# A change to a kernel

A Trainium2 kernel in Tile. Each change is traced through the code before it is run; then its result is given, and at the end why.

## The reference

~~~python
import jax, jax.numpy as jnp
from jax import lax
import numpy as np
D_MODEL = 1024
BATCH = 1
SEQ = 1024
DEPTH = 2
N_MIXERS = 2
CONV_WIDTH = 31
POOL_WINDOWS = (2, 4, 8, 16)
N_POOL_GROUPS = len(POOL_WINDOWS)
POOL_GROUP_DIM = D_MODEL // N_POOL_GROUPS
D_FF = ((8 * D_MODEL // 3 + 255) // 256) * 256
N_ADA = 6
EPS = 1e-6
N_CONV_LAYERS = (DEPTH + 1) // 2
N_POOL_LAYERS = DEPTH // 2
kernel_name = "hybrid_conformer_conv_multiscale_pool_trunk"
def rms_norm(x, g):
    xf = x.astype(jnp.float32)
    y = xf * lax.rsqrt(jnp.mean(xf * xf, axis=-1, keepdims=True) + EPS)
    return (y * g.astype(jnp.float32)).astype(x.dtype)
def layer_norm(x, g, b):
    xf = x.astype(jnp.float32)
    mu = jnp.mean(xf, axis=-1, keepdims=True)
    var = jnp.mean(jnp.square(xf - mu), axis=-1, keepdims=True)
    y = (xf - mu) * lax.rsqrt(var + EPS)
    return (y * g.astype(jnp.float32) + b.astype(jnp.float32)).astype(x.dtype)
def modulate(h, shift, scale):
    return h * (1.0 + scale[:, None, :]) + shift[:, None, :]
def conformer_conv(h, w1, b1, w_dw, b_dw, ln_g, ln_b, w2, b2):
    u = h @ w1 + b1
    a, g = jnp.split(u, 2, axis=-1)
    u = a * jax.nn.sigmoid(g)
    u = lax.conv_general_dilated(
        u, w_dw[:, None, :].astype(u.dtype),
        window_strides=(1,), padding=[(CONV_WIDTH - 1, 0)],
        dimension_numbers=("NWC", "WIO", "NWC"),
        feature_group_count=D_MODEL) + b_dw
    u = jax.nn.silu(layer_norm(u, ln_g, ln_b))
    return u @ w2 + b2
def multiscale_pool(h, w_grp, ls):
    B, S, D = h.shape
    hf = h.astype(jnp.float32).reshape(B, S, N_POOL_GROUPS, POOL_GROUP_DIM)
    cs = jnp.cumsum(hf, axis=1)
    cs = jnp.concatenate([jnp.zeros_like(cs[:, :1]), cs], axis=1)
    t = jnp.arange(S)
    pooled = []
    for gi, w in enumerate(POOL_WINDOWS):
        lo = jnp.maximum(t + 1 - w, 0)
        win_sum = cs[:, t + 1, gi] - cs[:, lo, gi]
        cnt = (t + 1 - lo).astype(jnp.float32)
        pooled.append(win_sum / cnt[None, :, None])
    pooled = jnp.stack(pooled, axis=2)
    mixed = (pooled - hf).astype(h.dtype)
    y = jnp.einsum("bsgc,gcd->bsgd", mixed, w_grp).reshape(B, S, D)
    return y * ls
def swiglu_ffn(h, w_gate, w_up, w_down):
    return (jax.nn.silu(h @ w_gate) * (h @ w_up)) @ w_down
def setup_inputs(seed: int = 0) -> dict:
    key = jax.random.key(seed)
    ks = iter(jax.random.split(key, 32))
    D, F = D_MODEL, D_FF
    nrm = lambda shape, s: jax.random.normal(next(ks), shape, jnp.float32) * s
    return {
        "x": nrm((BATCH, SEQ, D), 1.0),
        "c": nrm((BATCH, D), 1.0),
        "ada_w": nrm((DEPTH, D, N_ADA * D), 0.5 * D ** -0.5),
        "ada_b": nrm((DEPTH, N_ADA * D), 0.01),
        "norm_mix_g": 1.0 + nrm((DEPTH, D), 0.02),
        "norm_ffn_g": 1.0 + nrm((DEPTH, D), 0.02),
        "conv_w1": nrm((N_CONV_LAYERS, D, 2 * D), D ** -0.5),
        "conv_b1": nrm((N_CONV_LAYERS, 2 * D), 0.01),
        "conv_wdw": nrm((N_CONV_LAYERS, CONV_WIDTH, D), CONV_WIDTH ** -0.5),
        "conv_bdw": nrm((N_CONV_LAYERS, D), 0.01),
        "conv_ln_g": 1.0 + nrm((N_CONV_LAYERS, D), 0.02),
        "conv_ln_b": nrm((N_CONV_LAYERS, D), 0.01),
        "conv_w2": nrm((N_CONV_LAYERS, D, D), D ** -0.5),
        "conv_b2": nrm((N_CONV_LAYERS, D), 0.01),
        "pool_w": nrm((N_POOL_LAYERS, N_POOL_GROUPS, POOL_GROUP_DIM, POOL_GROUP_DIM), POOL_GROUP_DIM ** -0.5),
        "pool_ls": 1.0 + nrm((N_POOL_LAYERS, D), 0.02),
        "ffn_w_gate": nrm((DEPTH, D, F), D ** -0.5),
        "ffn_w_up": nrm((DEPTH, D, F), D ** -0.5),
        "ffn_w_down": nrm((DEPTH, F, D), F ** -0.5),
        "final_g": 1.0 + nrm((D,), 0.02),
    }
def reference(x, c, ada_w, ada_b, norm_mix_g, norm_ffn_g,
              conv_w1, conv_b1, conv_wdw, conv_bdw, conv_ln_g, conv_ln_b,
              conv_w2, conv_b2, pool_w, pool_ls,
              ffn_w_gate, ffn_w_up, ffn_w_down, final_g):
    c_act = jax.nn.silu(c)
    for i in range(DEPTH):
        mod = c_act @ ada_w[i] + ada_b[i]
        sh_m, sc_m, g_m, sh_f, sc_f, g_f = jnp.split(mod, N_ADA, axis=-1)
        h = modulate(rms_norm(x, norm_mix_g[i]), sh_m, sc_m)
        j = i // N_MIXERS
        if i % N_MIXERS == 0:
            y = conformer_conv(h, conv_w1[j], conv_b1[j], conv_wdw[j], conv_bdw[j],
                               conv_ln_g[j], conv_ln_b[j], conv_w2[j], conv_b2[j])
        else:
            y = multiscale_pool(h, pool_w[j], pool_ls[j])
        x = x + (1.0 + g_m)[:, None, :] * y
        h = modulate(rms_norm(x, norm_ffn_g[i]), sh_f, sc_f)
        y = swiglu_ffn(h, ffn_w_gate[i], ffn_w_up[i], ffn_w_down[i])
        x = x + (1.0 + g_f)[:, None, :] * y
    return rms_norm(x, final_g)
_drawn_inputs = setup_inputs
def setup_inputs(seed=0):
    import zlib
    import numpy as np
    out = dict(_drawn_inputs(seed))
    spreads = {}
    factors = {'ada_b': 2.817,
     'norm_mix_g': 3.078,
     'norm_ffn_g': 2.879,
     'conv_b1': 8.0,
     'conv_bdw': 5.308,
     'conv_ln_g': 3.871,
     'conv_ln_b': 8.0,
     'conv_b2': 5.964,
     'pool_ls': 4.758,
     'final_g': 2.836}
    for name, (base, spread) in spreads.items():
        noise = np.random.default_rng([zlib.crc32(name.encode()), seed]).standard_normal(out[name].shape)
        drawn = base * np.exp(spread * noise) if base else spread * noise
        out[name] = __import__('jax').numpy.asarray(drawn.astype(out[name].dtype))
    for name, factor in factors.items():
        out[name] = (out[name] * factor).astype(out[name].dtype)
    return out
~~~

## The kernel

This version passes the check below. Parts that the changes do not touch are left out, as marked.

~~~python
import math
from contextlib import ExitStack, contextmanager
import concourse.bass as bass
import concourse.tile as tile
from concourse import mybir
from concourse.masks import make_identity
from concourse._compat import with_exitstack
F32 = mybir.dt.float32
F32R = mybir.dt.float32r
I32 = mybir.dt.int32
AF = mybir.ActivationFunctionType
ALU = mybir.AluOpType
MUL, ADD, SUB = ALU.mult, ALU.add, ALU.subtract
P = 128
D = 1024
S = 1024
KT = D // P
F = 2816
NF = F // P
# ... lines 20 to 23 left out
PHALO = max(WINDOWS) - 1
# ... lines 25 to 46 left out
LATER = 300
# ... lines 48 to 54 left out
WHOLE = 6
# ... lines 56 to 59 left out
MADE_AHEAD = 3
OUT_AT = 5
DELAY = {"stats": 2.75, "spread": 1.5}
DELAY_FIRST = {"stats": 2.75, "spread": 2.6}
# ... lines 64 to 70 stand in the diff
for _name, _w in (
    ("ada_b", DEPTH * 6 * KT), ("norm_mix_g", DEPTH * KT), ("norm_ffn_g", DEPTH * KT),
    ("conv_b1", 2 * KT), ("conv_bdw", KT), ("conv_ln_g", KT), ("conv_ln_b", KT), ("conv_b2", KT),
    ("c", KT), ("pool_ls", KT), ("final_g", KT),
# ... lines 75 to 79 left out
class Chunk:
    def __init__(self, i):
        self.i = i
        self.t0, self.n = CHUNKS[i]
        self.width = HALO + self.n
        self.made = 0
# ... lines 86 to 90 left out
class Engine:
    def __init__(self, eng, key, clock, prices, order):
        self.eng, self.key, self.clock, self.prices, self.order = eng, key, clock, prices, order
        self.spent = 0.0
# ... lines 95 to 108 left out
def trunk(ctx, tc, xT, c, vec, ada, adan, w1, w2, wgu, wdn, wdp, wdq, wpl, wph, out):
# ... lines 110 to 112 left out
    V_ = Engine(nc.vector, "V", clock, PRICES["V"], lambda i: order(i))
    G_ = Engine(nc.gpsimd, "G", clock, PRICES["G"], lambda i: order(i))
    S_ = Engine(nc.scalar, "S", clock, PRICES["S"], lambda i: order(i))
# ... lines 116 to 118 left out
    behind = [False]
    edge = mybir.DependencyInfo(mybir.DependencyClass.NoSync, mybir.DependencyReason.DATA)
    def matmul(out, lhsT, rhs, start, stop, **kw):
        n = out.shape[-1]
        clock["PE"] += n / 2400 * (1 if rhs.dtype == F32R else 4) + fixed[0]
        last_mm[0] = nc.tensor.matmul(out, lhsT, rhs, start=start, stop=stop, **kw).ins.name
    def order(ins):
        if behind[0] and last_mm[0] is not None:
            tc.add_manual_dep(ins.ins, last_mm[0], edge, reason="behind the products")
# ... lines 128 to 133 left out
    def load_next(dst, src):
        d = nc.sync.dma_start(dst, src)
        if last_load[0] is not None:
            tc.add_manual_dep(d.ins, last_load[0], edge, reason="loads in order")
# ... lines 138 to 147 left out
    tmp = ctx.enter_context(tc.tile_pool(name="tmp", bufs=2))
# ... lines 149 to 160 left out
        behind[0] = not at_once
        before = {k: engines[k].spent for k in "VG"}
        with tc.high_priority(offset=0 if at_once else -LATER):
            moved = t.step(e)
        behind[0] = False
# ... lines 166 to 188 left out
    class Task:
        def __init__(self, gen, urgent=False, at=None, delay=None):
            self.delay = delay
            self.gen, self.done, self.urgent, self.until, self.mark = gen, False, urgent, 0.0, None
            tasks.insert(0 if urgent else len(tasks) if at is None else at, self)
        def step(self, e):
            if e != "V" or self.done or clock["PE"] < self.until and not forced[0]:
                return False
            try:
                if self.mark is None:
                    self.mark = clock["PE"] - V_.spent
                said = next(self.gen)
                if said == "wait":
                    return False
                if said in LOAD:
                    self.until = clock["PE"] + LOAD[said]
                    if said == "mean":
                        self.mark = None
                elif said is not None:
                    self.until = (self.mark + V_.spent if self.urgent else max(clock["V"], clock["S"])) + (self.delay or (DELAY if self.urgent or not lax[0] else DELAY_BEHIND))[said]
                    self.mark = None
            except StopIteration:
                self.done = True
                tasks.remove(self)
            return True
    chunks = A, B = [Chunk(0), Chunk(1)]
    TMPW = max(n for _, n in CHUNKS)
    def slot(ch, name, dt=F32R):
        return slots.tile([P, ch.n], dt, tag=f"s{ch.i}", name=nm(name))
    def wslot(ch, name, dt=F32, first=0, n=0):
# ... lines 219 to 230 left out
    def output(name, spread):
        if spread:
            alt[0] += 1
            if alt[0] % 4 == 0:
                return spare_bank(name)
        return bank(name)
    def temp(n, name="t", bufs=0):
        t = tmp.tile([P, TMPW], F32, tag=name if bufs else "t", name=nm(name), bufs=bufs or 4)
        return t[:, :n]
# ... lines 240 to 258 left out
    S_.activation(tmp.tile([P, 16], F32, tag="col0", name="first_act", bufs=1)[:, 0:1], ones[:, 0:1], AF.Silu)
# ... lines 260 to 275 left out
    scale_m, scale_f, gate_m, gate_f = (gains[:, i] for i in range(4))
    uhalo = spent["halos"][:, : KT * HALO].rearrange("p (k m) -> p k m", k=KT)
    phalo = uhalo[:, :, :PHALO]
    st = {}
    def ada_dot(w, l, j, k):
        b = (l * 6 + j) * KT + k
        V_.scalar_tensor_tensor(w, w, 1.0, cact, op0=MUL, op1=MUL, accum_out=mod[:, b : b + 1])
# ... lines 283 to 315 left out
        elif j in (2, 5):
# ... lines 317 to 320 left out
    Q = D // 4
    def ada_columns(js):
# ... lines 323 to 325 left out
        rows, done = None, iter(())
        for i, (j, k) in enumerate(todo):
            if i % ADA_BUFS == 0:
# ... lines 329 to 332 left out
                if rows is not None:
                    done, rows = columns_done(j - 1, rows, acc[:, Q : Q + KT]), None
# ... lines 335 to 341 left out
            if k == KT - 1:
                rows = tmp.tile([P, Q], F32, tag="rows", name=nm("rows"), bufs=1)
                S_.copy(rows, acc[:, :Q])
                if hold[0] is not None:
                    tc.add_manual_dep(S_.last.ins, st["silu"], edge, reason="behind the gate")
# ... lines 347 to 362 left out
    def copied(ins):
        copies.append(ins)
        if hold[0] is not None:
            tc.add_manual_dep(ins, hold[0], edge, reason="behind the squares")
# ... lines 367 to 381 left out
    def products(out, wt, k, act, first, last, o=0, n=None):
        wk = slice(k * P, (k + 1) * P)
        for i, (wp, a) in enumerate(((0, 0), (0, 1), (1, 0))):
            cols = act[a][:, o : o + n] if n else act[a]
            matmul(out, wt[wp][:, wk], cols, start=first and i == 0, stop=last and i == 2)
    def rsqrt(v, y, t, first=0):
        def do(issue, *args, **kw):
            with tc.high_priority(offset=first):
                issue(*args, **kw)
        do(V_.tensor_scalar, y.bitcast(I32), v.bitcast(I32), 1, None, op0=ALU.logical_shift_right)
        do(V_.tensor_scalar, y.bitcast(I32), y.bitcast(I32), -1, 0x5F3759DF, op0=MUL, op1=ADD)
        yield
        for _ in range(3):
# ... lines 395 to 400 left out
    def warm(count, home=None):
        if count:
            idle = (home or spare_bank)("idle")
            for _ in range(count):
                matmul(idle[:, :P], ones, ones, start=True, stop=True)
    def mean_rsqrt(acc, n, keep=False, tag="col1", warmed=0, more=(), cover=(int, int, int), first=0):
        count = n // P
        yield "stats"
        b = bank("var")
        parts = (acc, *more)
        cover[0]()
        for j, part in enumerate(parts):
            for i in range(count):
                matmul(b[:, i : i + 1], part[:, i * P : (i + 1) * P], ones[:, 0:1], start=not more or i + j == 0,
                       stop=part is parts[-1], **({"skip_group_check": True} if more else {}))
        warm(warmed)
        cover[1]()
        v, t = b[:, :count], b[:, 16 : 16 + count]
# ... lines 419 to 424 stand in the diff
            matmul(r[:, i * P : (i + 1) * P], col[:, i : i + 1].broadcast_to([P, P]), ident, start=True, stop=True)
        warm(0 if more else warmed)
        cover[2]()
        r = r[:, :n]
        if not keep:
            return r
        held = temp(n, "ny", 2)
        with tc.high_priority(offset=first):
# ... lines 433 to 440 stand in the diff
                self.acc = bank("acc") if self.psum else temp(ch.n, "acc", 2)
# ... lines 442 to 458 stand in the diff
                    S_.activation(sq, s, AF.Square)
                V_.tensor_tensor(acc, acc, sq, op=ADD)
            yield
        return acc
    def xsub(ch, k, o, n):
        return x[ch.i][k][:, o : o + n]
    def rms(ch, keep=False):
        acc = yield from sum_sq(x[ch.i], ch.n)
        return (yield from mean_rsqrt(acc, ch.n, keep))
# ... lines 468 to 473 left out
    def modulated(ch, l, ffn, h, rstd, k, lows=None):
        lk = l * KT + k
        t = temp(ch.n)
        sc = (scale_f if ffn else scale_m)[:, lk : lk + 1]
        sh = shift(l, 3 if ffn else 0, k)
        V_.scalar_tensor_tensor(t, x[ch.i][k], sc, rstd, op0=MUL, op1=MUL)
        if lows and k > 1:
            tc.add_manual_dep(V_.last.ins, lows[k - 2], edge, reason="in the products' order")
        hi, lo = h[k]
        S_.activation(hi, t, AF.Identity, bias=sh)
        V_.scalar_tensor_tensor(lo, t, sh, hi.bitcast(F32), op0=ADD, op1=SUB)
        if lows is not None:
            lows.append(V_.last.ins.name)
        st["low", ch.i] = V_.last.ins.name
    def norm(ch, l, ffn, key, keep=False, squares=None, **kw):
        h = [(slot(ch, "hhi"), slot(ch, "hlo")) for _ in range(KT)]
        st[key] = h
        if squares is not None:
            rstd = yield from mean_rsqrt(squares.acc, ch.n, keep, **kw)
        else:
            rstd = yield from rms(ch, keep)
# ... lines 495 to 503 left out
    class Own:
        def __init__(self, src):
            self.src = src
    def own(unit_):
# ... lines 508 to 545 left out
    def conv_glu(ch, p, ba, bg, behind_=None):
        u = st["u", ch.i, p]
        sg = temp(ch.n)
        S_.activation(sg, bg, AF.Sigmoid, bias=V("conv_b1", KT + p))
        if behind_ is not None:
            tc.add_manual_dep(S_.last.ins, behind_, edge, reason="behind the norm")
        V_.scalar_tensor_tensor(u[:, HALO:], ba, V("conv_b1", p), sg, op0=ADD, op1=MUL)
        if "tap" in st:
            tc.add_manual_dep(V_.last.ins, st["tap"], edge, reason="behind the taps given out so far")
# ... lines 555 to 603 left out
    class Taps:
        def __init__(self, ch, p):
            self.ch, self.p, self.done, self.urgent = ch, p, False, False
            self.next, self.acc, self.part, self.busy = 0, None, None, 0
            tasks.append(self)
        def step(self, e):
# ... lines 610 to 615 left out
            if self.next < CW - 1:
# ... lines 617 to 637 left out
                elif self.part is None:
                    self.part = window(n, "pa")
                    G_.tensor_scalar(self.part, u[:, j : j + n], w(j), 0.0, op0=MUL, op1=ADD)
                    if st.get("behind norm"):
                        tc.add_manual_dep(G_.last.ins, st.pop("behind norm"), synced, reason="behind the norm")
# ... lines 643 to 661 left out
    class Phased:
        def __init__(self, i):
            self.i, self.p = i, PHASED[i]
# ... lines 665 to 717 left out
    def silu_in_order(vs, rstd, hv, n):
        last = [None]
        def chained():
            if last[0] is not None:
                tc.add_manual_dep(V_.last.ins, last[0], edge, reason="as the products take them")
# ... lines 723 to 749 left out
        acc = temp(n, "acc", 2)
# ... lines 751 to 757 left out
        matmul(b, ones, acc, start=True, stop=True)
# ... lines 759 to 764 left out
        acc = yield from sum_sq([vs[k] for k in CENTRED], n)
        rstd = yield from mean_rsqrt(acc, n)
        S_.activation(tmp.tile([P, 16], F32, tag="col0", name=nm("col"), bufs=1)[:, 0:1], acc[:, 0:1], AF.Silu)
# ... lines 768 to 781 left out
    def conv_out(ch, squares, behind=None):
# ... lines 783 to 788 left out
        def emit_of(ds):
            def emit(take):
                del copies[:]
                wts = [take() for _ in ds]
                bs = [bank("y") for _ in ds]
# ... lines 794 to 800 left out
                if behind is not None and ds[-1] == KT - 1:
                    hold[0] = S_.last.ins.name
                    for ins in copies:
                        tc.add_manual_dep(ins, hold[0], edge, reason="behind the squares")
            return emit
        n = 2 if ch.i else 3
        for ds in [range(n), *((d,) for d in range(n, KT))]:
# ... lines 808 to 828 left out
    def pool_mixed(ch, k):
# ... lines 830 to 835 left out
        while have < w:
            first = PHALO - (w - 2 * have)
# ... lines 838 to 866 left out
    def update(ch, d, b, gate, l):
        xs = x[ch.i][d]
        V_.scalar_tensor_tensor(xs, b, gate[:, l * KT + d : l * KT + d + 1], xs, op0=MUL, op1=ADD)
    def ffn_p1(ch, l, f, pick, soon=False, home=None, first=0, every=4):
        def emit(take):
            h = st["h", ch.i]
            outs = [output(name, pick) for name in ("gate", "up")]
            for o in outs:
                wt = take()
                for k in range(KT):
                    products(o, wt, k, h[k], k == 0, k == KT - 1)
                    if k % every == every - 1:
                        pace()
            with tc.high_priority(offset=first):
                gated(ch, f, outs, soon, home=home)
        return emit, (wgu[l, f, 0], wgu[l, f, 1])
    def gated(ch, f, outs, soon=False, held=None, home=None):
# ... lines 884 to 895 left out
        for ins in held or ():
            tc.add_manual_dep(ins, st["silu"], edge, reason="behind the gate")
        V_.tensor_tensor(t, t, outs[1], op=MUL)
        S_.copy(hi, t)
        (V_ if soon else either(ch.n)).tensor_tensor(lo, t, hi.bitcast(F32), op=SUB)
    def ffn_first(ch, l, between):
        def emit(take):
            h = st["h", ch.i]
            outs = [output(name, False) for name in ("gate", "up", "gate")]
            wts = [take() for _ in outs]
            for k in range(KT):
                for o, wt in zip(outs, wts):
# ... lines 908 to 916 left out
            outs.append(output("up", False))
# ... lines 918 to 925 left out
    def ffn_p2(ch, l, fs, pick):
        def emit(take):
            wd = [take() for _ in fs]
            gs = [st.pop(("g", ch.i, f)) for f in fs]
            step_ = 1 if pick or fs[-1] != NF - 1 else 4
            for d0 in range(0, KT, step_):
                ds = range(d0, d0 + step_)
                bs = [output("dn", pick) for _ in ds]
                for i, (g, wt) in enumerate(zip(gs, wd)):
                    for d, b in zip(ds, bs):
                        products(b, wt, d, g, i == 0, i == len(gs) - 1)
                for d, b in zip(ds, bs):
                    update(ch, d, b, gate_f, l)
                pace()
        return emit, tuple(wdn[l, f] for f in fs)
    def ffn_four(ch, l, dp):
# ... lines 942 to 956 stand in the diff
        us = []
        ends = [NF - n for n in range(0, NF - start, GROUP)][::-1]
        for f0, f1 in zip([start] + ends, ends):
            fs = list(range(f0, f1))
            for i, f in enumerate(fs):
                us.append(ffn_p1(ch, l, f, pick))
                if i == (len(fs) - 1 if fs[-1] == NF - 1 else 0) and pend is not None:
                    us.append(pend)
            last = at_end and fs[-1] == NF - 1
            pend = ending(ch, l, fs) if last else ffn_p2(ch, l, fs, pick)
        us.append(pend)
        return us
    H = 256
    QUAD = D // 2
    LEFT, RIGHT = slice(0, H), slice(H, 2 * H)
    FRONT, BACK = slice(0, QUAD), slice(QUAD, D)
    f32 = lambda t: t.bitcast(F32)
    def combined(ch, homes=None):
        homes = homes or [chunks[1 - ch.i]] * (KT // 2)
        h = st["h", ch.i]
        got = st["T", ch.i] = []
        for k in range(KT // 2):
            whole = []
            for hi, lo in (h[k], h[k + KT // 2]):
                t = window(ch.n, "hf")
                V_.tensor_tensor(t, f32(hi), f32(lo), op=ADD)
                whole.append(t)
            a, b = whole
            q12, q34 = temp(ch.n, "tf"), temp(ch.n, "tf")
# ... lines 986 to 989 left out
            if k == KT // 2 - 2:
                st["rows", ch.i] = V_.last.ins.name
# ... lines 992 to 998 left out
            got.append(row)
            yield
    class Pair:
        def __init__(self, ch, l, f, which):
            self.ch, self.l, self.f, self.which, self.made = ch, l, f, which, None
# ... lines 1004 to 1012 left out
        def prepare(self, behind_rows=False):
# ... lines 1014 to 1017 left out
            def placed():
                if behind_rows:
                    tc.add_manual_dep(V_.last.ins, st["rows", self.ch.i], edge, reason="behind the combined rows")
# ... lines 1021 to 1052 left out
        S_.activation(lo, raw, AF.Copy, scale=-1.0)
# ... lines 1054 to 1060 left out
    class Downs:
        def __init__(self, ch, l, fs, dps):
            self.ch, self.l, self.fs, self.dps = ch, l, fs, dps
            self.todo = [d for dp in dps for d in (2 * dp, 2 * dp + 1)]
            self.tiles, self.raw = {}, None
# ... lines 1066 to 1098 left out
    def ffn_pair(ch, l, me, following, downs, later, plain_first=False):
        def emit(take):
# ... lines 1101 to 1103 left out
            h, T = st["h", ch.i], st["T", ch.i]
# ... lines 1105 to 1160 left out
            else:
# ... lines 1162 to 1165 left out
                for i, t in enumerate((r, q)):
# ... lines 1167 to 1174 left out
    def alone(downs, later=None):
        def emit(take):
            if later is not None:
                later.fetch()
            while downs.todo:
                downs.slot(lambda n: output(n, True))
# ... lines 1181 to 1184 left out
    def ffn_mixed(ch, l, plain, until, at_end=False, beside=None, beside_at=0):
        soon = plain == 2
        before = []
        for f in range(0, plain, 2):
            before += [ffn_p1(ch, l, f, True), ffn_p1(ch, l, f + 1, True, soon)]
            if f:
                before.insert(-1, own(ffn_p2(ch, l, [f - 2, f - 1], True)))
        mates = [Pair(ch, l, f, which) for f in range(plain, until, 2) for which in range(2)]
        mine, theirs = [None] * len(mates), []
        for i, f in enumerate(range(plain - 2, until - 2, 2)):
            first, second = Downs(ch, l, (f, f + 1), (0, 1)), Downs(ch, l, (f, f + 1), (2, 3))
            for at, d in ((2 * i + 1, first), (2 * i + 2, second)):
                if at < len(mates):
                    mine[at] = d
                else:
                    theirs.append(d)
        last, = theirs
        before.insert(-1, (lambda take: mine[1].fetch(), ()))
        paired = [(lambda take: mates[0].prepare(soon), ())]
        for i, me in enumerate(mates):
            if i + 1 == len(mates):
# ... lines 1206 to 1212 stand in the diff
        rest = ffn(ch, l, True, at_end, until, ffn_p2(ch, l, [until - 2, until - 1], True))
        rest[1:1] = [alone(last)]
        rest[-3:-1] = rest[-2], rest[-3]
        for i in (4, -1):
            rest[i] = own(rest[i])
        return before, paired, rest
# ... lines 1219 to 1225 stand in the diff
            if again is not None:
                low_by_dma(src, hi, lo, again)
# ... lines 1228 to 1233 stand in the diff
                    self.halves("w11", self.raws[0][:, FRONT])
                    self.halves("w12", self.raws[0][:, BACK], self.srcs[0][:, BACK] if self.early else None)
        def prepare(self):
            if self.made is not None:
                return
            self.front()
            x1, x4 = self.raws
            a11, a12, a21, a22 = x1[:, FRONT], x1[:, BACK], x4[:, FRONT], x4[:, BACK]
# ... lines 1242 to 1247 stand in the diff
                s2 = summed(s1, a11)
                self.halves("s2", s2)
                self.halves("s1", s1)
                self.halves("s3", summed(a11, a21, "ny"))
                self.halves("s4", summed(s2, a12))
                self.halves("w22", a22, self.srcs[1][:, BACK] if self.early else None)
            self.made = self.parts
    class JointDowns(Downs):
        def __init__(self, l, fs, dps, chs):
            super().__init__(None, l, fs, dps)
            self.todo = [(d, ch) for ch in chs for d in self.todo]
        def slot(self, out=None):
# ... lines 1260 to 1262 left out
            b = (out or spare_bank)("dn")
            for i, f in enumerate(self.fs):
                g = st["g", ch.i, f]
                for j, (wp, a) in enumerate(((0, 0), (0, 1), (1, 0))):
                    matmul(b, wt[:, wp, i, (d % 2) * P : (d % 2 + 1) * P], g[a], start=i + j == 0, stop=i == 1 and j == 2)
            update(ch, d, b, gate_f, self.l)
# ... lines 1269 to 1271 left out
    class Ring:
        def __init__(self):
            self.tiles, self.n, self.queue, self.made = None, 0, [], {}
        def make(self, count):
            if self.tiles is None:
                whole = [wts.tile([P, D], F32R, tag="w", name=nm("ring")) for _ in range(2)]
                self.tiles = [t[:, o : o + QUAD] for t in whole for o in (0, QUAD)]
            for _ in range(count):
# ... lines 1280 to 1285 left out
                with tc.high_priority(offset=-PREPARED):
# ... lines 1287 to 1290 left out
    class Seven:
        def __init__(self, l, fs, half):
            self.l, self.fs, self.half = l, fs, half
            self.todo = [(block, j) for block in ORDER for j in range(2)]
            self.raw, self.sums, self.banks = None, None, {}
            ring.queue += [(self, block) for block in ORDER]
        def fetch(self):
            if self.raw is not None:
                return
            first = self.half * H
# ... lines 1301 to 1323 left out
        def slot(self, out=None):
# ... lines 1325 to 1338 left out
            if block in ("w11", "w12", "w22"):
                at, scale = (high, minus) if block == "w22" else (low, plus)
# ... lines 1341 to 1347 left out
            else:
                at, scale = (low, plus) if block in ("s2", "s4") else (high, minus)
# ... lines 1350 to 1353 left out
    def wholes():
        st["whole"] = []
        for h in st["h", 0]:
            t = slot(B, "whole", F32)
            V_.tensor_tensor(t, f32(h[0]), f32(h[1]), op=ADD)
            tc.add_manual_dep(V_.last.ins, st["low", 0], edge, reason="behind the rows")
            st["whole"].append(t)
            yield
    def joint_rows():
        half = KT // 2
        for name in ("t1", "t4"):
            st["kept", name] = [[kept.tile([P, 512], F32, name=nm(name)) for _ in range(2)] for _ in range(half)]
        st["kept", "front"] = [kept.tile([P, 512], F32, name=nm("front")) for _ in range(half)]
# ... lines 1367 to 1375 left out
        def keep(name, k, tiles):
            for dst, t in zip(st["kept", name][k], tiles):
                sync.dma_start(dst, f32(t))
        def scaled(k):
            t = temp(512)
# ... lines 1381 to 1383 left out
        for k in range(half):
# ... lines 1385 to 1389 left out
            def second():
                hb[k + half] = split(d, (slot(B, "hhi"), slot(B, "hlo")))
# ... lines 1392 to 1397 left out
            q = temp(512) if last else d
            V_.scalar_tensor_tensor(q, a, -1.0, d, op0=MUL, op1=SUB)
            st["t2"].append(split(q, [wslot(B if k else A, n, F32R, at * ALIGN, 512) for n, at in zip(("t2hi", "t2lo"), T2_AT[k])]))
            V_.scalar_tensor_tensor(b, q, -1.0, b, op0=MUL, op1=SUB)
            yield
            st["t1"].append(split(a, [slot(B, n) for n in ("t1hi", "t1lo")]))
            keep("t1", k, st["t1"][k])
            yield
            st["t3"].append(split(e, [wslot(B if last else A, n, F32R, at * ALIGN, 512) for n, at in zip(("t3hi", "t3lo"), T3_AT[k])]))
            passing = lambda: slot(B, "t4") if k < half // 2 else tmp.tile([P, PHALO + TMPW], F32R, tag="win", name=nm("t4"), bufs=3)[:, :512]
            keep("t4", k, split(b, [passing() for _ in range(2)]))
# ... lines 1409 to 1414 stand in the diff
            tiles = [slot(home, name) for _ in range(2)]
            for src, t in zip(st["kept", name][k], tiles):
                sync.dma_start(f32(t), src)
            got.append(tiles)
        return got
    def joint_unit(l, me, following, downs, later, first=False, last=False):
        def emit(take):
# ... lines 1422 to 1424 left out
            if first:
# ... lines 1426 to 1432 left out
            ra, rb, qb = temp(512), temp(512), temp(512)
            if later is not None:
                later.fetch()
            slots_at = () if first else SLOTS
            at = [0]
            def block(out, part, acts, start, came=None):
                for k, act in enumerate(acts):
                    cols = slice(k * P, (k + 1) * P)
                    if came is not None:
                        came.append(last_mm[0])
                    for i, (wp, x_) in enumerate(((0, 0), (0, 1), (1, 0))):
                        matmul(out, w[part][wp][:, cols], act[x_], start=start and k + i == 0, stop=k == half - 1 and i == 2,
                               skip_group_check=True)
                    at[0] += 1
                    if at[0] in slots_at and downs:
# ... lines 1448 to 1455 left out
            if up:
                sg = st["sg"]
                if "blocks" not in st:
# ... lines 1459 to 1461 left out
                    for key in ("t1", "t2", "t3", "t4"):
                        st["blocks"][key] = [firsts.tile([P, 512], F32R, tag="x", name=nm(key)) for _ in range(2)]
            block(a, "w11", ha[:half], True)
            S_.copy(ra, a)
            if x[0] is not None and not first:
                st["kept", "x"] = [kept.tile([P, 512], F32, name=nm("x")) for _ in range(KT)]
                for dst, t in zip(st["kept", "x"], x[0]):
# ... lines 1469 to 1475 left out
            if last:
                front = []
                for src in st["kept", "front"]:
                    t = slot(A, "front", F32)
                    sync.dma_start(t, src)
                    front.append(t)
            if first:
                for each in downs:
                    while each.todo:
                        each.slot(lambda n: output(n, True))
                finish(T["rows"])
            pace()
            block(a, "s2", st["t2"], False)
            S_.copy(rb, a)
            block(right, "s1", st.pop("t1"), True)
# ... lines 1491 to 1496 stand in the diff
                reserve[0] = 3
                used[0] -= 2
                st["ahead"]()
            block(a, "s3", st["t3"], False)
# ... lines 1501 to 1503 left out
            if later is not None and ring.tiles is None:
                minus = st["minus"] = tmp.tile([P, KT], F32, tag="minus", name="minus", bufs=1)
                V_.tensor_scalar(minus, gate_f[:, l * KT : (l + 1) * KT], -1.0, None, op0=MUL)
                s_ = wide("scaled")
                st["scaled"] = s_[:, :512], s_[:, 512:]
                st["pieces"] = [spent[n] for n in ("taps", "halos", "ccols")] + [tmp.tile([P, Q], F32, tag="rows", name=nm("piece"), bufs=1)]
# ... lines 1510 to 1521 left out
            elif up:
# ... lines 1523 to 1528 left out
            if last:
                for k, t in enumerate(front):
# ... lines 1531 to 1537 left out
            else:
                st["t1"] = streamed("t1", B)
            if not up:
                st["sg"] = [window(512, "sg") for _ in range(3)] + [temp(512, "ny", 2)]
                for i, (t, src) in enumerate(zip(st["sg"], (ra, rb, qb, a))):
                    S_.activation(t, src, AF.Silu, scale=-1.0 if i > 1 else 1.0)
            else:
                qa = temp(512)
                with tc.high_priority(offset=LATER):
                    V_.scalar_tensor_tensor(qa, a, -1.0, sg[3], op0=MUL, op1=MUL)
                    given("g21", qa)
            if up and last:
# ... lines 1550 to 1552 left out
                for t, src in zip(x[0], st["kept", "x"]):
                    d = nc.gpsimd.dma_start(t, src)
                    tc.add_manual_dep(d.ins, came[3], synced, reason="behind the streamed block")
            elif up:
# ... lines 1557 to 1560 left out
    def ffn_joint(l, start):
        mates = [Joint(l, f, which) for f in range(start, NF, 2) for which in range(2)]
        whole = lambda f, chs: [JointDowns(l, (f, f + 1), dps, chs) for dps in ((0, 1), (2, 3))]
        mine = [whole(start - 2, (A,)), []]
        for f in range(start, NF - 2, 2):
            mine += [[Seven(l, (f, f + 1), half)] for half in range(2)]
        mine += [[each] for each in whole(NF - 2, (B, A))]
        mates[0].early = True
# ... lines 1569 to 1574 stand in the diff
                    each.load(dp)
        us = [(begin, ())]
        for i, me in enumerate(mates):
            later = mine[i + 1]
            us.append(joint_unit(l, me, mates[i + 1] if i + 1 < len(mates) else None, mine[i], later[0] if later else None,
                                 i == 0, i + 1 == len(mates)))
        (second,), (final,) = mine[-2:]
        return us, [alone(second, final), alone(final)]
    def ending(ch, l, fs):
# ... lines 1584 to 1587 left out
        def normed(o, n, parts, last):
            steps = mean_rsqrt(parts[0], n, not last, warmed=WARM_LAST if last else 0, more=parts[1:])
            for said in steps:
                if said in ("stats", "spread"):
                    yield
                if said == "spread":
# ... lines 1594 to 1597 left out
            if last:
                held = temp(n, "ny", 2)
# ... lines 1600 to 1607 left out
        def emit(take):
            wd = [take() for _ in fs]
            gs = [st.pop(("g", ch.i, f)) for f in fs]
            behind_it = iter(())
            for s, (o, n) in enumerate(ENDS):
                pair = temp(2 * n, "acc", 2)
                parts = [pair[:, :n], pair[:, n:]]
                banks = {}
                for d in range(KT):
# ... lines 1617 to 1624 left out
                    sq = parts[d] if d < 2 else temp(n)
# ... lines 1626 to 1642 left out
        acc = yield from sum_sq(x[ch.i], ch.n, wide("acc"))
# ... lines 1644 to 1652 left out
    acc = temp(A.n, "acc", 2)
    for k in range(KT):
        sq = temp(A.n) if k else acc
# ... lines 1656 to 1663 left out
    for h in range(2):
        S_.activation(cact[:, h * 512 : h * 512 + 512], spread_c[h], AF.Silu, scale=float(D))
        tc.add_manual_dep(S_.last.ins, squared, edge, reason="behind the squares")
# ... lines 1667 to 1679 left out
    def behind_that(name, reason):
        tc.add_manual_dep(V_.last.ins, name, edge, reason=reason)
# ... lines 1682 to 1691 left out
    at = behind_that(summed, "while the tensor engine sums")
    gain_of(0)
    v, t = b[:, :count], b[:, 16 : 16 + count]
    V_.tensor_scalar(v, v, EPS, None, op0=ADD)
    at = behind_that(at, "in order")
    col = tmp.tile([P, 16], F32, tag="col1", name=nm("col"), bufs=1)[:, :count]
    now(rsqrt(v, col, t))
    rooted = V_.last.ins.name
# ... lines 1700 to 1707 left out
    for k in range(KT + 1):
# ... lines 1709 to 1721 left out
        if k < KT:
# ... lines 1723 to 1737 left out
            else:
# ... lines 1739 to 1744 left out
                tc.add_manual_dep(S_.last.ins, first_hi, edge, reason="the first tile reads the bank")
                V_.tensor_tensor(wt[1], raw, wt[0].bitcast(F32), op=SUB)
                at = behind_that(t_last, "in order")
# ... lines 1748 to 1752 left out
    early = []
    for i in range(2):
        early.append(load_weight(w1[FIRST, i], load=load_next))
# ... lines 1756 to 1758 left out
    for k in range(KT):
        sq = window(B.n, "sq") if k else acc_b
# ... lines 1761 to 1767 left out
    T = {}
# ... lines 1769 to 1795 left out
        squares.acc = acc_b
# ... lines 1797 to 1808 left out
        conv_in((B, p), later=p == rest[-2])
# ... lines 1810 to 1854 left out
    def pool_stats(ch, into=None):
        acc = yield from sum_sq(x[ch.i], ch.n, into)
        steps = st["spread", ch.i] = mean_rsqrt(acc, ch.n, True, "col2")
        for said in steps:
            if said == "spread":
                break
            yield said
    def pool(ch):
        st["mx"] = True
        yield from pool_h(ch, 1)
        for k in range(KT):
            yield from pool_mixed(ch, k)
    unit(lambda take: (lax.__setitem__(0, True), st.__setitem__("taps_done", True)))
# ... lines 1868 to 1870 left out
    def pooled(us, ch, out_at):
# ... lines 1872 to 1874 left out
        for i, (e, ws) in enumerate(us):
            if i == out_at:
                need(("pool", ch.i))
                squares = Squares(ch)
# ... lines 1879 to 1881 left out
                put(("nf", ch.i), lambda: norm(ch, 1, True, ("hn", ch.i), True, squares), True, delay=DELAY_AMONG)
            unit(e, *ws)
        need(("nf", ch.i))
        unit(lambda take: st.__setitem__(("h", ch.i), st["hn", ch.i]))
    def put_eager(name, gen):
        def emit(take):
            T[name] = Task(gen(), False, 0)
            T[name].eager = True
            for _ in range(2):
                step(T[name], "V")
        unit(emit)
    def paired(ch, us):
        need(("T", ch.i))
        add(us)
    before, pairs, rest = ffn_mixed(B, 0, PLAIN, UNTIL)
    put(("T", 1), lambda: combined(B))
    add(before[:2])
    put(("stats", 0), lambda: pool_stats(A))
    add(before[2:])
    need(("stats", 0))
# ... lines 1902 to 1908 stand in the diff
        yield
    def pool_whole(ch):
        while ("rstd", ch.i) not in st:
            yield "wait"
        st["spread", ch.i] = given(("rstd", ch.i))
# ... lines 1914 to 1920 stand in the diff
            forced[0] = True
            while not T["pool", 1].done and ("mx", 1, 4 * pair + 4) not in st:
                step(T["pool", 1], "V")
            forced[0] = False
            emit(take)
            if pair:
                T["nf", 1] = Task(mixed_norm(squares_b), True, delay=DELAY_MIXED)
                rows = T["rows"] = Task(joint_rows(), False, 0)
# ... lines 1929 to 1935 stand in the diff
            reserve[0] = 2
        return emit, u[1]
    add([p1(0)])
    put_eager("wholes", wholes)
    add([rest[-1]])
    put(("stats", 1), lambda: stats_whole(B), True, delay=DELAY_WHOLE)
    put_eager(("pool", 1), lambda: pool_whole(B))
    four = [ffn_four(A, 1, dp) for dp in range(4)]
    add([p1(1), p1(2), p1(3), four[0], four[1], mixer(0), four[2], mixer(1), four[3], p1(4), holding(p1(5))])
    need(("nf", 1))
    joint, last = ffn_joint(1, WHOLE)
    add(joint)
    before, pairs, rest = ffn_mixed(B, 1, 2, WHOLE, True, ("final_a", lambda: final(A)))
    before[0] = own(before[0])
    add(before[:1])
    put_eager(("T", 1), lambda: combined(B, (A, A, B, B)))
    add(last[:1] + before[1:] + last[1:])
    paired(B, pairs)
    add(rest)
    run_units(W_BUFS, early)
def kernel(x, c, ada_w, ada_b, norm_mix_g, norm_ffn_g, conv_w1, conv_b1, conv_wdw, conv_bdw, conv_ln_g,
# ... lines 1957 to 1959 left out
    from concourse.bass_utils import run_bass_kernel_spmd as _run
    A = lambda a: np.ascontiguousarray(np.asarray(a))
    rows = lambda a: np.asarray(a).reshape(-1, P)
    vec = np.concatenate([rows(v) for v in (
# ... lines 1964 to 1969 left out
    for i, p in enumerate(PHASED):
# ... lines 1971 to 1995 left out
    for name, a in arrays.items():
        feed[f"in_{name}_dram"] = a
        args.append(nc.dram_tensor(f"in_{name}_dram", a.shape, mybir.dt.from_np(a.dtype), kind="ExternalInput").ap())
    args.append(nc.dram_tensor("out_0_dram", (P, KT, S), F32, kind="ExternalOutput").ap())
# ... lines 2000 to 2004 left out
~~~

## The check

Each version is built for the chip and then run in the instruction-level simulator with its race detector on. The run must end, and the outputs must be finite and agree with the reference within bounds. A version can fail by a data race, a semaphore race, a deadlock, NaN or inf, wrong values, a read of memory that it has not written, or a refusal by the build. The simulator fills memory that was never written with NaN and refuses most reads of bytes that still belong to an earlier tile. Tile gives a tile its slot at its first write; tiles of one tag take their slots in the order in which the code first writes them, while other ready work may be reordered; a deadlock over slots is found when the kernel is built.

## Change 1, to the kernel above

~~~diff
--- before.py
+++ after.py
@@ -64,7 +64,7 @@
 DELAY_AMONG = {"stats": 2.75, "spread": 4.2}
 DELAY_BEHIND = {"stats": 8, "spread": 4}
 DELAY_WHOLE = {"stats": -2.0, "spread": 1.0}
-DELAY_MIXED = {"stats": 3.4, "spread": 1.5}
+DELAY_MIXED = {"stats": 2.4, "spread": 1.0}
 MX_AT = (0, 1, 0, 1, 1, 0, 1, 0)
 _COLS = {}
 _n = 0
@@ -419,6 +419,7 @@
         V_.tensor_scalar(v, v, EPS, None, op0=ADD)
         col = tmp.tile([P, 16], F32, tag=tag, name=nm("col"), bufs=1)[:, :count]
         yield from rsqrt(v, col, t, first)
+        st["rooted"] = V_.last.ins.name
         yield "spread"
         r = spare_bank("rstd") if "taps_done" in st else bank("rstd")
         for i in range(count):
@@ -433,8 +434,8 @@
             S_.copy(held, r)
         return held
     class Squares:
-        def __init__(self, ch, psum=False):
-            self.ch, self.acc, self.psum = ch, None, psum
+        def __init__(self, ch, psum=False, own=0):
+            self.ch, self.acc, self.psum, self.own = ch, None, psum, own
         def add(self, k):
             ch = self.ch
             if self.acc is None:
@@ -442,17 +443,25 @@
                 S_.activation(self.acc, x[ch.i][k], AF.Square)
             else:
                 sq = temp(ch.n)
-                S_.activation(sq, x[ch.i][k], AF.Square)
+                if k >= KT - self.own:
+                    V_.tensor_tensor(sq, x[ch.i][k], x[ch.i][k], op=MUL)
+                else:
+                    S_.activation(sq, x[ch.i][k], AF.Square)
                 was = self.acc
                 if self.psum and k == KT - 1:
                     self.acc = temp(ch.n, "acc", 2)
                 V_.tensor_tensor(self.acc, was, sq, op=ADD)
-    def sum_sq(srcs, n, into=None, first=0):
+    def sum_sq(srcs, n, into=None, first=0, own=0):
         acc = None
-        for s in srcs:
+        for i, s in enumerate(srcs):
             if acc is None:
                 acc = temp(n, "acc", 2) if into is None else into[:, :n]
                 S_.activation(acc, s, AF.Square)
+            elif i >= len(srcs) - own:
+                sq = temp(n)
+                with tc.high_priority(offset=first):
+                    V_.tensor_tensor(sq, s, s, op=MUL)
+                V_.tensor_tensor(acc, acc, sq, op=ADD)
             else:
                 sq = temp(n)
                 with tc.high_priority(offset=first):
@@ -942,15 +951,18 @@
         def emit(take):
             wt = take()
             gs = [st["g", ch.i, f] for f in range(4)]
-            for d in (2 * dp, 2 * dp + 1):
-                b = output("dn", True)
+            both = (2 * dp, 2 * dp + 1)
+            for ds in (both,) if dp == 0 else ((d,) for d in both):
+                bs = [output("dn", True) for _ in ds]
                 for i, g in enumerate(gs):
-                    at = slice(i * 2 * P + (d % 2) * P, i * 2 * P + (d % 2 + 1) * P)
-                    for j, (wp, a) in enumerate(((0, 0), (0, 1), (1, 0))):
-                        matmul(b, wt[wp][:, at], g[a], start=i + j == 0, stop=i == 3 and j == 2)
+                    for d, b in zip(ds, bs):
+                        at = slice(i * 2 * P + (d % 2) * P, i * 2 * P + (d % 2 + 1) * P)
+                        for j, (wp, a) in enumerate(((0, 0), (0, 1), (1, 0))):
+                            matmul(b, wt[wp][:, at], g[a], start=i + j == 0, stop=i == 3 and j == 2)
                     if i == 1:
                         pace()
-                update(ch, d, b, gate_f, l)
+                for d, b in zip(ds, bs):
+                    update(ch, d, b, gate_f, l)
                 pace()
         return emit, (wdq[dp],)
     def ffn(ch, l, pick, at_end=False, start=0, pend=None):
@@ -1206,7 +1218,7 @@
                 paired.append((lambda take: reserve.__setitem__(0, 2), ()))
             paired.append(ffn_pair(ch, l, me, mates[i + 1] if i + 1 < len(mates) else None, mine[i], (mine + [last])[i + 1], soon and i == 0))
             if i == beside_at and beside is not None:
-                paired.append((lambda take: T.__setitem__(beside[0], Task(beside[1]())), ()))
+                paired.append((lambda take: T.__setitem__(beside[0], Task(beside[1](), delay=DELAY_AMONG)), ()))
         paired.append((lambda take: last.load(last.dps[1]), ()))
         if at_end:
             return before, paired, [alone(last), ending(ch, l, [until - 2, until - 1])]
@@ -1219,7 +1231,10 @@
     class Joint(Pair):
         def __init__(self, l, f, which):
             super().__init__(B, l, f, which)
-            self.parts, self.early = {}, False
+            self.parts, self.early, self.after = {}, False, None
+        def placed(self):
+            if self.after is not None:
+                tc.add_manual_dep(V_.last.ins, self.after, edge, reason="behind the rows")
         def halves(self, name, src, again=None):
             t = wts.tile([P, D], F32R, tag="w", name=nm("w"))
             hi, lo = self.parts[name] = t[:, FRONT], t[:, BACK]
@@ -1228,6 +1243,7 @@
                 return
             S_.copy(hi, src)
             V_.tensor_tensor(lo, src, f32(hi), op=SUB)
+            self.placed()
         def front(self):
             if "w11" not in self.parts:
                 with tc.high_priority(offset=-PREPARED):
@@ -1242,6 +1258,7 @@
             def summed(a, b, tag="acc"):
                 t = temp(QUAD, tag, 2)
                 V_.tensor_tensor(t, a, b, op=ADD)
+                self.placed()
                 return t
             with tc.high_priority(offset=-PREPARED):
                 s1 = summed(a21, a22)
@@ -1409,6 +1426,7 @@
             yield
             if last:
                 second()
+        st["rows", 1] = V_.last.ins.name
     def streamed(name, home):
         got = []
         for k in range(KT // 2):
@@ -1491,6 +1509,8 @@
             S_.copy(qb, right)
             t4 = streamed("t4", B)
             if following is not None:
+                if first:
+                    following.after = st["rows", 1]
                 following.prepare()
                 st["ahead"]()
             else:
@@ -1569,6 +1589,7 @@
         for each in mine[0]:
             each.early = True
         def begin(take):
+            mates[0].after = st["rooted"]
             mates[0].front()
             for each in mine[0]:
                 for dp in each.dps:
@@ -1902,7 +1923,7 @@
     paired(B, pairs)
     pooled(rest[:-1], A, OUT_AT)
     def stats_whole(ch):
-        acc = yield from sum_sq(x[ch.i], ch.n, first=LATER)
+        acc = yield from sum_sq(x[ch.i], ch.n, first=LATER, own=2)
         st["rstd", ch.i] = yield from mean_rsqrt(acc, ch.n, True, "col2", first=LATER)
     def given(key):
         return st.pop(key)
@@ -1914,7 +1935,7 @@
         yield from pool(ch)
     def mixed_norm(squares):
         st["rstd", 1] = yield from mean_rsqrt(squares.acc, 512, True, first=LATER)
-    squares_b = Squares(B)
+    squares_b = Squares(B, own=2)
     def mixer(pair):
         emit, ws = pool_out(B, 1, pair, squares_b)
         def until(take):
@@ -1929,7 +1950,7 @@
                 rows.eager = True
         return until, ws
     home = lambda f: "pair" if f + 2 >= WHOLE else "wide" if f + 3 == WHOLE else None
-    p1 = lambda f: ffn_p1(A, 1, f, True, f + 5 > WHOLE, home(f), LATER if f + 5 > WHOLE else 0, 2 if f == 1 else 4)
+    p1 = lambda f: ffn_p1(A, 1, f, True, f + 5 > WHOLE, home(f), LATER if f + 5 > WHOLE else 0, 2 if f in (1, 4) else 4)
     def holding(u):
         def emit(take):
             u[0](take)
~~~

### Trace

1. The hunks in order.
- `DELAY_MIXED`: smaller delays for the `mixed_norm` task; alters trace order only.
- `mean_rsqrt`: records the name `st["rooted"]`.
- `Squares` and `sum_sq`: new `own`; the last `own` squares move from ScalarE to VectorE; `tmp` tag "t" (4 slots), tag "acc" (2 slots).
- `ffn_four`: for `dp == 0` two PSUM banks from `output("dn", True)` are open together.
- `ffn_mixed`: the "final_a" task gets `DELAY_AMONG`.
- `Joint.placed`, called in `halves` and `summed`: NoSync edges on VectorE.
- `joint_rows`: records `st["rows", 1]`.
- `joint_unit`, `begin`: set `after`.
- `stats_whole`, `squares_b`: `own=2`.
- `p1`: `every` becomes 2 for f = 4.

2. New squares in `sum_sq`. With 8 sources and `own=2`, `len(srcs) - own` is 6. Trip 0 writes `acc` by `S_.activation(acc, s, AF.Square)`. Trips 1 to 5 take the old branch. Trips 6 and 7 run `V_.tensor_tensor(sq, s, s, op=MUL)` and then `acc += sq`. All eight terms enter once, and `s * s` is the same quantity. The `yield` after the branches stands at loop level, so the new `elif` reaches it too. Other callers have `own=0`, where `i >= 8` never holds.

3. Is the operand legal? Both inputs are the same tile `x[ch.i][k]`. The Trainium skill, "PSUM — Partial Sum Buffer", states that a VectorE instruction may take at most one tensor input from PSUM. `update` uses `x` beside the bank `b` as second input, so it is not in PSUM. Both inputs start at the same partition, being one access pattern. The output `sq` is an F32 `temp` in SBUF. The lines that declare the dtype of B's `x` tiles are left out; `update` already reads them on VectorE with no bitcast.

4. `Squares.add` with `own=2`: `k >= KT - self.own` holds for k = 6 and 7. The first call has `self.acc is None` and squares on ScalarE whatever k is. Later calls write `sq` on one engine or the other, then `V_.tensor_tensor(self.acc, was, sq, op=ADD)`. Does tag "t" cycle differently? One `temp(ch.n)` per trip as before, written once and read once by the following add, so slot count and release point are unchanged. The VectorE neighbours are the `update`-style write of `x[k]` before and the add after; Tile tracks both read-after-write pairs. `conv_out` uses `hold[0] = S_.last.ins.name` after squares, but that path builds `Squares` with `own=0`. Whether `pool_out` uses `S_.last` is in lines left out.

5. `ffn_four`, indices. For `dp = 0`, `both = (0, 1)` and the loop runs once with `ds = (0, 1)`. At i = 0: d = 0 gives `at` = 0:128, d = 1 gives 128:256. At i = 1: 256:384 and 384:512. At i = 3: 768:896 and 896:1024, inside the 1024 columns of `wt`. Each bank gets `start` at i = j = 0 and `stop` at i = 3, j = 2, twelve matmuls each, as before. For dp = 1 to 3 the generator yields `(d,)`, e.g. (6,), (7,) at dp = 3, and the old order returns. The conditional expression parses as `(both,) if dp == 0 else (generator)`, which iterates correctly.

6. Can one group's `start` clear the other's written-bits? The same skill page states that a first matmul clears the bits of the whole bank holding its output, and only that bank. `bs` holds two separate tiles, both live until their `update`, and each PSUM tile is padded to its own bank. So d = 1's start leaves d = 0's partial sum accumulating.

7. Can two open banks exhaust a tag? `output` with `spread` true returns `bank(name)` or, every fourth call, `spare_bank(name)`; two consecutive calls hit the spare at most once. `ffn_p1` with `pick` true holds two outputs across `pace()` calls in the same manner: `outs = [output(name, pick) for name in ("gate", "up")]`, and `ffn_p2` holds four when `step_` is 4. The bank tag therefore has room for two plus what a paced task takes: at i = 1 both banks have had their first write, so a task's `bank("var")` comes third in write order. If it had to wait for `bs[0]`, its matmul would stand ahead of the remaining products; with at least four slots it waits only on older tiles. The call count of `output` is still two per dp, so `alt[0]` runs as before. One `pace()` pair is lost at dp = 0, which shifts task progress only.

8. `st["rooted"]`: who writes it before `begin` reads it? Every `mean_rsqrt` does after `rsqrt`. `need(("nf", 1))` precedes `add(joint)`, and `T["nf", 1]` is `mixed_norm`, so the key exists and names a VectorE instruction already traced. `begin` is a unit emit, so it runs after that `need`.

9. `st["rows", 1]` in `joint_unit`. With `first`, `finish(T["rows"])` is printed before `block(a, "s2", ...)`, and the read `following.after = st["rows", 1]` comes after `block(right, "s1", ...)`. The generator has ended, so the new last line of `joint_rows` has run. Without that line the key would still hold the layer-0 name from `combined(B)`.

10. Does the shared key harm `Pair.prepare(behind_rows)`? It reads `st["rows", self.ch.i]` with B, index 1. The later `combined(B, (A, A, B, B))` overwrites the key at k = 2, and `paired` runs `need(("T", 1))` before `mates[0].prepare(soon)`. The pairs see the name from `combined`.

11. Can the edges form a cycle? Each runs from the instruction just traced to an earlier-traced one, on the same engine. A cycle needs the earlier instruction to wait, directly or through others, for a slot that the later one, or work behind it, frees. The `rsqrt` target writes `col` or its PSUM tile, both first written before `front()` is traced. The last instruction of `joint_rows` writes a `slot(B, ...)` half; the slot it needs is freed by readers traced before it, not by `summed` or `halves` of `mates[1]`. Tags "acc", "ny" and "w" are first written in code order, and those Joint tiles come later in that order. In `halves`, the `low_by_dma` path returns before `placed()`, so `V_.last` is always the instruction just issued. `Joint.__init__` sets `after` to None, so other mates add nothing. `Pair.prepare` has a local `placed`, which does not clash with the method.

12. Delays and `every`. `DELAY_MIXED` and `DELAY_AMONG` both hold the keys "stats" and "spread" that `mean_rsqrt` yields. `Task(gen, delay=...)` matches the signature. With `every = 2`, `pace()` runs at k = 1, 3, 5, 7 in place of 3, 7. These move where `mixed_norm`, `joint_rows` and `final(A)` are traced, and thus the order of first writes on "t", "ny" and the banks. `mixed_norm` takes `temp(n, "ny", 2)` earlier; the other "ny" user nearby is `summed(a11, a21, "ny")`, traced later. `final(A)` now resumes sooner than under `DELAY_BEHIND`, taking `spare_bank("rstd")` at another point among the pairs. The bodies of `pace`, `spare_bank`, `reserve` and `final` are left out, so the slot order there cannot be run by hand.

13. Weighing. The arithmetic is unchanged, the new operands are legal, both names are written before they are read, and the edges point backwards. No printed line shows a fault certain on any schedule. The remaining exposure is a slot deadlock from the moved tasks of step 12. The riskiest new access is the interleaved accumulation in `ffn_four`, closed by `bs = [output("dn", True) for _ in ds]`, one tile per group. The forecast is a pass.

Verdict before the run: it passes the check (chance of passing: 80 in 100).

### Result

The version passed the check.

## Why change 1 passed

A near version gave wrong values:

~~~text
output 0 (1, 1024, 1024): relative error 5.248e-02 (under 2e-2 is asked for); farthest at (0, 637, 87): 4.461950302124023 for 5.79768180847168
~~~

From that version to this one:

~~~diff
--- before.py
+++ after.py
@@ -462,4 +462,5 @@
                 with tc.high_priority(offset=first):
                     V_.tensor_tensor(sq, s, s, op=MUL)
+                V_.tensor_tensor(acc, acc, sq, op=ADD)
             else:
                 sq = temp(n)
~~~

The rule comes from the code: in `sum_sq` every source must be squared once and added into `acc` once. The change gives the last `own` sources a branch of their own, and that branch needs its own add, because the old add sits inside the `else`. With eight sources and `own=2` in `stats_whole`, trips 6 and 7 take the `elif`. The line `V_.tensor_tensor(acc, acc, sq, op=ADD)` there keeps all eight terms.

The near version lacks exactly that line. It squares tiles 6 and 7 and drops them, so the mean square for chunk B holds six of eight tiles, about 3/4 of the true value. `rstd` then comes out about 1.155 times too large (the root of 4/3; recomputed, not run). Nothing unwritten is read and no order is broken, so the output stays finite and wrong: relative error 5.248e-02, farthest at (0, 637, 87). Token 637 likely lies in chunk B; `CHUNKS` is not printed.

The new squares read one non-PSUM tile twice. In `ffn_four` each open group has its own tile from `output("dn", True)`, and the Trainium skill, "PSUM — Partial Sum Buffer", states that a first matmul clears bits only in its own bank. The version was not run on the chip.

The trace in hindsight. Step 2 decided it: it ran trips 6 and 7 and found the add in the new branch. Step 7 is false in "One `pace()` pair is lost at dp = 0" only if read as more than two calls: four become two, which agrees. Step 9's "would still hold the layer-0 name" holds as well. Step 12 is partly false: under `DELAY_AMONG` the wait after "stats" falls from 8 to 2.75, but the wait after "spread" rises from 4 to 4.2, so `final(A)` does not resume sooner at both; and `summed` is not the only other "ny" user nearby, since `stats_whole` (with `keep` true) and the `st["sg"]` line take "ny" tiles too. 

Steps 3, 4 and 12 rested on left-out lines (the dtype of `x`, `pool_out`, `pace`, `spare_bank`, `final`); step 7 inferred the bank count and step 11 the last slot of `joint_rows`. The pass does not confirm those readings one by one, but it settles what hung on them for the build and the simulator: no slot deadlock, no cycle from the new edges, no refusal.

To carry over. When a change adds a branch to an accumulation loop to move part of the work to another engine, run the loop by hand and count that each term is both produced and added on every branch. A dropped add gives finite wrong values and no race.
